# Swapping PSUM banks between the two FFN halves, rounding weights one unit earlier, and regrouping the recurrent-step matmuls

A Trainium2 kernel in raw Bass, reviewed for correctness before it was run.

## The reference

~~~python
import jax, jax.numpy as jnp
from jax import lax
import numpy as np
D_MODEL = 2048
BATCH = 1
SEQ = 256
DEPTH = 1
N_META = 16
EPS = 1e-6
HG_HEADS = 8
HG_KDIM = 128
HG_VDIM = 128
HG_WIDTH_K = HG_HEADS * HG_KDIM
HG_WIDTH_V = HG_HEADS * HG_VDIM
HG_CHUNK = 64
AT_HEADS = 8
AT_HDIM = 128
AT_WIDTH = AT_HEADS * AT_HDIM
IDX_HEADS = 16
IDX_HDIM = 64
IDX_TOPK_MAX = 256
Q_BLOCK = 128
D_FF = 5632
CONV_W = 3
IN_SIZES = (HG_WIDTH_K, HG_WIDTH_K, HG_WIDTH_V, HG_WIDTH_V,
            AT_WIDTH, AT_WIDTH, AT_WIDTH,
            IDX_HEADS * IDX_HDIM, IDX_HDIM, IDX_HEADS,
            D_MODEL, D_MODEL)
D_IN = sum(IN_SIZES)
kernel_name = "hgrn2_dsa_gated_hybrid_block"
def rmsnorm(x, w):
    xf = x.astype(jnp.float32)
    y = xf * lax.rsqrt(jnp.mean(xf * xf, axis=-1, keepdims=True) + EPS)
    return (y * w.astype(jnp.float32)).astype(x.dtype)
def split_cols(z, sizes):
    offs = []
    acc = 0
    for s in sizes[:-1]:
        acc += s
        offs.append(acc)
    return jnp.split(z, offs, axis=-1)
def hgrn2_mix(q_raw, f_raw, i_raw, g_raw, lb, norm_w):
    B, T, _ = q_raw.shape
    f32 = jnp.float32
    H, dk, dv, C = HG_HEADS, HG_KDIM, HG_VDIM, HG_CHUNK
    q = jax.nn.silu(q_raw.astype(f32))
    z = f_raw.astype(f32)
    lbf = lb.astype(f32)
    lf = jnp.log(lbf + (1.0 - lbf) * jax.nn.sigmoid(z))
    kc = (1.0 - lbf) * jax.nn.sigmoid(-z)
    v = i_raw.astype(f32)
    pad = (-N_META) % C
    Tp = T + pad
    N = Tp // C
    def to_chunks(a, d):
        a = jnp.pad(a, ((0, 0), (pad, 0), (0, 0)))
        return a.reshape(B, N, C, H, d).transpose(1, 0, 3, 2, 4)
    mask = jnp.tril(jnp.ones((C, C), dtype=bool))
    def step(S, inp):
        qc, kcc, vc, lfc = inp
        b = jnp.cumsum(lfc, axis=2)
        o_inter = jnp.einsum('bhtd,bhde->bhte', qc * jnp.exp(b), S)
        diff = b[:, :, :, None, :] - b[:, :, None, :, :]
        decay = jnp.exp(jnp.where(mask[None, None, :, :, None], diff, -jnp.inf))
        A = jnp.einsum('bhtd,bhtsd,bhsd->bhts', qc, decay, kcc)
        o = o_inter + jnp.einsum('bhts,bhse->bhte', A, vc)
        b_last = b[:, :, -1:, :]
        S = jnp.exp(b_last[:, :, 0, :])[..., None] * S + jnp.einsum(
            'bhsd,bhse->bhde', kcc * jnp.exp(b_last - b), vc)
        return S, o
    S0 = jnp.zeros((B, H, dk, dv), f32)
    _, o = lax.scan(step, S0, (to_chunks(q, dk), to_chunks(kc, dk),
                               to_chunks(v, dv), to_chunks(lf, dk)))
    o = o.transpose(1, 0, 3, 2, 4).reshape(B, Tp, H, dv)[:, pad:]
    o = rmsnorm(o, norm_w) * jax.nn.silu(g_raw.astype(f32).reshape(B, T, H, dv))
    return o.reshape(B, T, H * dv).astype(q_raw.dtype)
def causal_dwconv(u, w, b):
    Cn = u.shape[-1]
    y = lax.conv_general_dilated(u, w[:, None, :].astype(u.dtype), window_strides=(1,),
                                 padding=[(CONV_W - 1, 0)],
                                 dimension_numbers=('NWC', 'WIO', 'NWC'),
                                 feature_group_count=Cn)
    return y + b.astype(u.dtype)
def dsa_mix(q, k, v, qi, ki, wi, topk):
    B, T, _ = q.shape
    f32 = jnp.float32
    q = q.reshape(B, T, AT_HEADS, AT_HDIM)
    k = k.reshape(B, T, AT_HEADS, AT_HDIM)
    v = v.reshape(B, T, AT_HEADS, AT_HDIM)
    qi = qi.reshape(B, T, IDX_HEADS, IDX_HDIM)
    wi = wi * (IDX_HEADS ** -0.5)
    nb = -(-T // Q_BLOCK)
    Tq = nb * Q_BLOCK
    def blocks(a):
        a = jnp.pad(a, [(0, 0), (0, Tq - T)] + [(0, 0)] * (a.ndim - 2))
        return a.reshape((B, nb, Q_BLOCK) + a.shape[2:]).swapaxes(0, 1)
    key_pos = jnp.arange(T)
    gather = jax.vmap(lambda a, i: a[i])
    def block(inp):
        bi, qb, qib, wib = inp
        qpos = bi * Q_BLOCK + jnp.arange(Q_BLOCK)
        causal = key_pos[None, :] <= qpos[:, None]
        s_idx = jnp.einsum('bqhd,bsd->bqhs', qib, ki) * (IDX_HDIM ** -0.5)
        score = jnp.einsum('bqh,bqhs->bqs', wib, jax.nn.relu(s_idx)).astype(f32)
        score = jnp.where(causal[None], score, -jnp.inf)
        _, sel = lax.top_k(score, topk)
        valid = sel <= qpos[None, :, None]
        k_sel = gather(k, sel)
        v_sel = gather(v, sel)
        logits = jnp.einsum('bqhd,bqkhd->bqhk', qb, k_sel).astype(f32) * (AT_HDIM ** -0.5)
        logits = jnp.where(valid[:, :, None, :], logits, -jnp.inf)
        p = jax.nn.softmax(logits, axis=-1).astype(v.dtype)
        return jnp.einsum('bqhk,bqkhd->bqhd', p, v_sel)
    out = lax.map(block, (jnp.arange(nb), blocks(q), blocks(qi), blocks(wi)))
    return out.swapaxes(0, 1).reshape(B, Tq, AT_WIDTH)[:, :T]
def setup_inputs(seed: int = 0) -> dict:
    key = jax.random.key(seed)
    ks = jax.random.split(key, 20)
    nrm = jax.random.normal
    f32 = jnp.float32
    def gain(k, shape):
        return 1.0 + 0.02 * nrm(k, shape, f32)
    return {
        "x": nrm(ks[0], (BATCH, SEQ, D_MODEL), f32),
        "meta_tokens": nrm(ks[1], (N_META, D_MODEL), f32),
        "attn_norm_w": gain(ks[2], (DEPTH, D_MODEL)),
        "w_in": nrm(ks[3], (DEPTH, D_MODEL, D_IN), f32) * D_MODEL ** -0.5,
        "hgrn_lb_logits": 0.5 * nrm(ks[4], (DEPTH + 1, HG_WIDTH_K), f32),
        "hgrn_norm_w": gain(ks[5], (DEPTH, HG_VDIM)),
        "idx_k_norm_w": gain(ks[6], (DEPTH, IDX_HDIM)),
        "w_branch_hgrn": nrm(ks[7], (DEPTH, HG_WIDTH_V, D_MODEL), f32) * HG_WIDTH_V ** -0.5,
        "w_branch_dsa": nrm(ks[8], (DEPTH, AT_WIDTH, D_MODEL), f32) * AT_WIDTH ** -0.5,
        "w_out": nrm(ks[9], (DEPTH, D_MODEL, D_MODEL), f32) * D_MODEL ** -0.5,
        "ffn_norm_w": gain(ks[10], (DEPTH, D_MODEL)),
        "w_ffn_gate": nrm(ks[11], (DEPTH, D_MODEL, D_FF), f32) * D_MODEL ** -0.5,
        "w_ffn_up": nrm(ks[12], (DEPTH, D_MODEL, D_FF), f32) * D_MODEL ** -0.5,
        "ffn_conv_w": nrm(ks[13], (DEPTH, CONV_W, D_FF), f32) * CONV_W ** -0.5,
        "ffn_conv_b": 0.01 * nrm(ks[14], (DEPTH, D_FF), f32),
        "w_ffn_down": nrm(ks[15], (DEPTH, D_FF, D_MODEL), f32) * D_FF ** -0.5,
        "final_norm_w": gain(ks[16], (D_MODEL,)),
    }
def reference(x, meta_tokens, attn_norm_w, w_in, hgrn_lb_logits, hgrn_norm_w, idx_k_norm_w,
              w_branch_hgrn, w_branch_dsa, w_out, ffn_norm_w, w_ffn_gate, w_ffn_up,
              ffn_conv_w, ffn_conv_b, w_ffn_down, final_norm_w):
    B, L, _ = x.shape
    topk = min(IDX_TOPK_MAX, L // 4)
    meta = jnp.broadcast_to(meta_tokens.astype(x.dtype)[None], (B, N_META, D_MODEL))
    h = jnp.concatenate([meta, x], axis=1)
    lbs = jnp.cumsum(jax.nn.softmax(hgrn_lb_logits.astype(jnp.float32), axis=0), axis=0)
    for l in range(DEPTH):
        u = rmsnorm(h, attn_norm_w[l])
        z = u @ w_in[l]
        hq, hf, hi, hg, aq, ak, av, iq, ik, iw, ga, gb = split_cols(z, IN_SIZES)
        y_h = hgrn2_mix(hq, hf, hi, hg, lbs[l], hgrn_norm_w[l])
        y_a = dsa_mix(aq, ak, av, iq, rmsnorm(ik, idx_k_norm_w[l]), iw, topk)
        m = (jax.nn.sigmoid(ga) * (y_h @ w_branch_hgrn[l])
             + jax.nn.sigmoid(gb) * (y_a @ w_branch_dsa[l]))
        h = h + m @ w_out[l]
        u = rmsnorm(h, ffn_norm_w[l])
        a = causal_dwconv(u @ w_ffn_gate[l], ffn_conv_w[l], ffn_conv_b[l])
        h = h + (jax.nn.silu(a) * (u @ w_ffn_up[l])) @ w_ffn_down[l]
    return rmsnorm(h, final_norm_w)[:, N_META:]
_drawn_inputs = setup_inputs
def setup_inputs(seed=0):
    import zlib
    import numpy as np
    out = dict(_drawn_inputs(seed))
    spreads = {}
    factors = {'attn_norm_w': 2.87,
     'hgrn_lb_logits': 2.773,
     'hgrn_norm_w': 6.902,
     'idx_k_norm_w': 3.861,
     'ffn_norm_w': 3.937,
     'ffn_conv_b': 28.5,
     'final_norm_w': 8.42}
    for name, (base, spread) in spreads.items():
        noise = np.random.default_rng([zlib.crc32(name.encode()), seed]).standard_normal(out[name].shape)
        drawn = base * np.exp(spread * noise) if base else spread * noise
        out[name] = __import__('jax').numpy.asarray(drawn.astype(out[name].dtype))
    for name, factor in factors.items():
        out[name] = (out[name] * factor).astype(out[name].dtype)
    return out
~~~

## The kernel before

This version passed the check below.

Parts that the change does not touch are left out, as marked.

~~~python
from contextlib import ExitStack
import concourse.bass as bass
from concourse import mybir
F32 = mybir.dt.float32
F32R = mybir.dt.float32r
ACT = mybir.ActivationFunctionType
ALU = mybir.AluOpType
AX = mybir.AxisListType
ds = bass.ds
P = 128
D = 2048
KT = D // P
META, SEQ = 16, 256
T = META + SEQ
T0 = META - 2
TQ = T - T0
HEADS = 8
FF = 5632
FT = FF // P
FH = FT // 2
CH = 16
NC = T // CH
IDXH = 16
TOPK = 64
EPS = 1e-6
SCALE = float(P) ** -0.5
BIG = 2.0 ** 100
FUTURE = -2.0 ** 126
TAKEN = -2.0 ** 127
U_IQ = 0
U_KI = U_IQ + 8
U_QFI = U_KI + 2
U_GATE = U_QFI + 24
U_ATT = U_GATE + 32
U_G = U_ATT + 24
U_MERGE = U_G + 8
U_OUT = U_MERGE + 16
U_FF = U_OUT + 16
U_DOWN = U_FF + 2 * FH
U_FF2 = U_DOWN + FH
U_DOWN2 = U_FF2 + 2 * FH
U_END = U_DOWN2 + FH
C_HQ, C_HG, C_AQ, C_IQ, C_IK, C_IW, C_GA, C_GB = 0, 3072, 4096, 7168, 8192, 8256, 8272, 10320
V_ATTN, V_FFN, V_LB0, V_LB1, V_HGN, V_IDXK, V_CB = 0, 16, 32, 40, 48, 49, 50
V_A = 94
V_C0, V_C1, V_B = 0, 44, 88
V_C2, V_FIN, V_C = 0, 44, 60
ZB = HEADS * T * 4
class Steps:
    def __init__(self, sem):
        self.sem, self.base, self.per, self.i, self.j = sem, 0, 0, None, 0
    def enter(self, i, per):
        self.base, self.i, self.per, self.j = self.base + self.j, i, per, 0
    def leave(self, times):
        assert self.j == self.per, (self.j, self.per)
        self.base, self.i, self.j = self.base + self.per * times, None, 0
    def value(self):
        return self.base + self.j if self.i is None else self.i * self.per + (self.base + self.j)
    def link(self, eng, ins):
        ins.then_inc(self.sem, 1)
        self.j += 1
        eng.wait_ge(self.sem, self.value())
def hybrid_block(nc, x, meta_tokens, attn_norm_w, w_in, hgrn_lb_logits, hgrn_norm_w, idx_k_norm_w,
# ... lines 64 to 66 left out
    with ctx:
        SLAB = 212832
        ctx.enter_context(nc.sbuf_tensor("slab", [P, SLAB // 4], F32))
        ORIGIN = 16512
# ... lines 71 to 81 left out
        UA = 98304
# ... lines 83 to 86 left out
        R = [133120 + ZB * j for j in range(9)]
        BIAS = R[8]
        STG = BIAS + 2304
        CON = STG + 4112
# ... lines 91 to 162 left out
        ps = [ctx.enter_context(nc.psum_tensor(f"ps{i}", [P, 512], F32)) for i in range(8)]
        gate_spill = nc.dram_tensor("gate_spill", (P, 2 * KT, TQ), F32).ap()
        def sem(name):
            return ctx.enter_context(nc.semaphore(name))
# ... lines 167 to 277 left out
        N_PANELS = U_END // 2
# ... lines 279 to 281 left out
        def _(sp):
# ... lines 283 to 294 left out
            for half in range(2):
                sp.dma_start(vec_rows[V_IDXK:V_IDXK + 1, 0, 64 * half:64 * half + 64],
                             idx_k_norm_w).then_inc(vec_in, 16)
            def load(p, slot, source, guarded=True):
                if guarded:
                    sp.wait_ge(lo_ready, 2 * p - 2)
                sp.dma_start(raw[slot][:], source).then_inc(landed[slot], 16)
            def columns(first, count, source, c0):
                with sp.Fori(0, count // 2) as i:
# ... lines 304 to 324 left out
            for half, (u_ff, u_down) in enumerate(((U_FF, U_DOWN), (U_FF2, U_DOWN2))):
                with sp.Fori(0, FH // 2) as i:
                    for b, src in ((0, wg_cols), (1, wu_cols)):
                        load(2 * i + (u_ff // 2 + b), (u_ff // 2 + b) % 2,
                             src[:, :, ds(256 * i + half * FH * P, 256)])
                def down(p, slot, row):
                    sp.wait_ge(lo_ready, 2 * p - 2)
                    sp.dma_start(raw_d[slot], wd_rows[:, row, :]).then_inc(landed[slot], 16)
                first = u_down // 2
                down(first, first % 2, slice(half * FH, half * FH + 2))
# ... lines 335 to 342 left out
        def _(pool):
            steps = Steps(pool_step)
            for tile in (ident, bias2, onehot):
                pool.memset(tile[:], 0.0).then_inc(pool_step, 1)
            pool.memset(ones[:], 1.0).then_inc(consts, 1)
            pool.memset(keep[:], 1.0).then_inc(pool_step, 1)
# ... lines 349 to 378 left out
            pool.wait_ge(spilled[1], 16 * 16)
            def stage(c, slot):
                tok = ds(c * CH, CH)
                pool.tensor_copy(k_st[slot][:], z_k[:, :, tok]).then_inc(staged, 1)
                pool.tensor_copy(v_st[slot][:], z_v[:, :, tok]).then_inc(staged, 1)
                pool.tensor_copy(q_st[slot][:], z_q[:, :, tok]).then_inc(staged, 1)
                pool.tensor_copy(a_st[slot][:], band[:, :, tok]).then_inc(staged, 1)
            for c in range(2):
                stage(c, c)
# ... lines 388 to 400 left out
            with pool.Fori(1, 8) as h:
                pool.wait_ge(logits, h)
                stage_head(h)
            def gate_pair(n, slot):
                pool.dma_start(gates[slot][:], gate_spill[:, :, :].rearrange("p (g k) t -> p g k t", g=2)
                               [:, :, n, :]).then_inc(gate_in[slot], 16)
            pool.wait_ge(o_gated, 1)
            for n in range(4):
                gate_pair(n, n)
            with pool.Fori(1, 4) as i:
                for a in range(4):
                    pool.wait_ge(m_ready, 4 * i + (a - 3))
                    pool.dma_start(gates[a][:], gate_spill[:, :, :].rearrange("p (g k) t -> p g k t", g=2)
                                   [:, :, ds(4 * i + a, 1), :].rearrange("p g k t -> p g (k t)"))\
                        .then_inc(gate_in[a], 16)
            def x_panel(slot, cols):
                pool.dma_start(x_st[slot][:, 1:3, :], x_rows[:, :, cols]).then_inc(x_st_in[slot], 16)
                pool.dma_start(x_st[slot][0:META, 0, :], meta_tokens[:, cols]).then_inc(x_st_in[slot], 16)
            def squares(n, tile, last=False):
                pool.wait_ge(out_free, n + 3)
                src = h_res[:, tile, :].rearrange("p a t -> p (a t)")
# ... lines 422 to 441 left out
        def _(pe):
            mm = nc.tensor.matmul
            def products(acc, s, ks, mov_hi, mov_lo, wk=None, first=0, last=KT - 1):
                for k in ks:
                    mm(acc, w_hi[s][:, k, :], mov_hi(k), start=(k == first), stop=False)
                    mm(acc, w_hi[s][:, k, :], mov_lo(k), start=False, stop=False)
                    ins = mm(acc, w_lo[s][:, k, :], mov_hi(k), start=False, stop=(k == last))
                return ins
            def tokens(t0, hi=u_hi, lo=u_lo, end=T):
                return lambda k: hi[:, k, t0:end], lambda k: lo[:, k, t0:end]
            def project(n, s, bank, t0, parts=((0, KT),), between=()):
                pe.wait_ge(lo_ready, n + 1)
                for q, (a, b) in enumerate(parts):
                    ins = products(ps[bank][:, 0:T - t0], s, range(a, b), *tokens(t0))
                    if q == len(parts) - 1:
                        ins.then_inc(projected, 1)
                    if q < len(between):
                        between[q]()
# ... lines 460 to 465 left out
            for k in range(KT):
# ... lines 467 to 473 left out
                ins.then_inc(x_turned, 1)
            pe.wait_ge(ul_ready, KT)
            with pe.Fori(0, 2) as i:
                for u in range(4):
# ... lines 478 to 483 left out
            pe.wait_ge(key_sq, 1)
            mm(ps[2][:, 0:T], ones[:], k_sq[:], start=True, stop=True).then_inc(key_sum, 1)
            pe.wait_ge(z_free, 12)
            for t in range(2):
# ... lines 488 to 509 left out
            with pe.Fori(0, 4) as i:
                for u in range(8):
                    n = U_GATE + u
                    pe.wait_ge(gates_free, 8 * i + (u + 1))
                    project(8 * i + n, n % 4, n % 2, T0)
                    if u == 0:
                        pe.wait_ge(band_taken, i + 1)
                    for s in (2 * u, 2 * u + 1):
                        pe.wait_ge(pair_ready, 16 * i + (s + 1))
                        for a in range(2):
                            o = ps[2 + a][0:CH, 0:T].rearrange("p (c t) -> p c t", t=CH)[:, :, s:CH]
                            r = pairs[s % 2][:, NC * a:NC * a + NC, s:CH]
                            ins = mm(o, onehot[:, 15 - s:31 - s], r, start=(s == 0), stop=(s == CH - 1))
                        ins.then_inc(band_used, 1)
            def turn(k, slot, h0, wait_stage):
                pe.wait_ge(staged, wait_stage)
                for j in range(4):
                    nc.tensor.transpose(ps[2][0:CH, P * j:P * j + P], k_st[slot][:, h0 + j, :], ident[:])
                for j in range(4):
                    ins = nc.tensor.transpose(ps[3][0:CH, P * j:P * j + P], v_st[slot][:, h0 + j, :], ident[:])
                ins.then_inc(turned, 1)
            def step(k, slot, h0, update=True):
                pe.wait_ge(tok_copied, 2 * k + 2)
                pe.wait_ge(state_ready, k + 2)
                for j in range(4):
                    o = ps[5][:, CH * j:CH * j + CH]
                    mm(o, state[:, h0 + j, :], q_st[slot][:, h0 + j, :], start=True, stop=False)
                    ins = mm(o, v_tok[:, j, :], a_st[slot][:, h0 + j, :], start=False, stop=True)
                if update:
                    for j in range(4):
                        ins = mm(ps[4][:, P * j:P * j + P], k_tok[:, j, :], v_tok[:, j, :], start=True, stop=True)
                ins.then_inc(step_done, 1)
            pe.wait_ge(gates_free, 32 + 2)
            with pe.Fori(0, 2) as i:
                k = 0
                for u in range(12):
                    n = U_ATT + u
                    pe.wait_ge(z_free, 12 * i + (n - 32 + 1))
                    def half(k):
                        c = k // 2
                        return 16 * i + k, c % 2, 4 * (k % 2), 32 * i + 4 * (c + 1)
                    kk, slot, h0, st = half(k)
                    turn(kk, slot, h0, st)
                    if u % 3 == 0:
                        k2, slot2, h02, st2 = half(k + 1)
                        def mid(a=(kk, slot, h0), b=(k2, slot2, h02, st2)):
                            step(*a)
                            turn(*b)
                        project(12 * i + n, n % 4, n % 2, 0, ((0, 8), (8, KT)),
# ... lines 559 to 567 left out
            with pe.Fori(0, 2) as i:
                for u in range(4):
# ... lines 570 to 578 left out
                    mm(ps[4][0:2, T:T + CH], qkv_st[:, 0, T0:META], qkv_st[:, 1, 0:CH],
                       start=True, stop=True).then_inc(logits, 1)
                    def turn_p(i=i, u=u):
                        pe.wait_ge(p_ready, 4 * i + (u + 1))
# ... lines 583 to 598 left out
            for h in range(HEADS):
# ... lines 600 to 603 left out
                if h >= 4:
                    pe.wait_ge(o_std, h - 3)
                mm(ps[4 + h % 4][:, 0:TQ], ones[:], o_sq[:, h, :], start=True, stop=True).then_inc(o_sum, 1)
            pe.wait_ge(yh_ready, 1)
            with pe.Fori(0, 4) as i:
                for u in range(4):
# ... lines 610 to 614 left out
                    products(ps[bank + 1][:, 0:TQ], s, range(8, 16), lambda k: ya_hi[:, k - 8, :],
                             lambda k: ya_lo[:, k - 8, :], first=8, last=15).then_inc(projected, 1)
            pe.wait_ge(merge_free, 18)
            pe.wait_ge(m_ready, 16)
            with pe.Fori(0, 4) as i:
                for u in range(4):
                    n = U_OUT + u
                    if u % 2 == 0:
                        pe.wait_ge(x_st_in[u // 2], 32 * i + 32)
                    pe.wait_ge(out_free, 4 * i + (u + 1))
                    bank = 2 + u % 2
                    for t in range(2):
                        nc.tensor.transpose(ps[bank][:, META + P * t:META + P * t + P],
                                            x_st[u // 2][:, 1 + t, P * (u % 2):P * (u % 2) + P], ident[:])
                    nc.tensor.transpose(ps[bank][:, 0:META], x_st[u // 2][0:META, 0, P * (u % 2):P * (u % 2) + P],
                                        ident[0:META, 0:META]).then_inc(xt_turned, 1)
                    pe.wait_ge(lo_ready, 4 * i + (n + 1))
                    products(ps[u % 2][:, 0:TQ], n % 4, range(KT), lambda k: m_hi[:, k, :], lambda k: m_lo[:, k, :])\
                        .then_inc(projected, 1)
            pe.wait_ge(ssq_ready, 1)
            mm(ps[4][:, 0:TQ], ones[:], ssq[:], start=True, stop=True).then_inc(ssq_sum, 1)
            for half, (u_ff, u_down) in enumerate(((U_FF, U_DOWN), (U_FF2, U_DOWN2))):
                if half == 0:
                    pe.wait_ge(out_free, 18)
                    pe.wait_ge(u2l_ready, KT)
                else:
                    pe.wait_ge(down_added, 8)
                with pe.Fori(0, FH // 2) as i:
                    for u in range(4):
                        n = u_ff + u
                        t0, cols = (0, TQ) if u < 2 else (2, SEQ)
                        pe.wait_ge(lo_ready, 4 * i + (n + 1))
                        pe.wait_ge(ff_taken, 4 * i + (2 * FH * half + u + 1))
                        products(ps[u][:, 0:cols], n % 4, range(KT), *tokens(t0, m_hi, m_lo, TQ)).then_inc(projected, 1)
                def down(n, s, u, tile):
                    pe.wait_ge(lo_ready, n + 1)
                    first = isinstance(tile, int) and tile == 0
                    for kk in range(2):
                        t = tile + kk
                        mh, ml = ((hid_hi[:, t, :], hid_lo[:, t, :]) if first else
                                  (hid_hi[:, ds(t, 1), :].rearrange("p a t -> p (a t)"),
                                   hid_lo[:, ds(t, 1), :].rearrange("p a t -> p (a t)")))
                        for g in range(8):
                            acc = ps[4 * u + g // 2][:, SEQ * (g % 2):SEQ * (g % 2) + SEQ]
                            w = 8 * kk + g
                            mm(acc, w_hi[s][:, w, :], mh, start=(first and kk == 0 and g % 2 == 0), stop=False,
                               skip_group_check=True)
                            mm(acc, w_hi[s][:, w, :], ml, start=False, stop=False, skip_group_check=True)
                            ins = mm(acc, w_lo[s][:, w, :], mh, start=False, stop=True, skip_group_check=True)
                    ins.then_inc(projected, 1)
                pe.wait_ge(ff_taken, 2 * FH * (half + 1) + 4)
                pe.wait_ge(hidl_ready, FH * (half + 1))
                for u in range(2):
                    down(u_down + u, (u_down + u) % 4, u, 0)
                with pe.Fori(0, 5) as i:
                    for u in range(4):
                        n = u_down + 2 + u
                        down(4 * i + n, n % 4, u % 2, 4 * i + (2 + 2 * (u // 2)))
            for b in range(8):
                pe.wait_ge(f_sq_ready, b + 1)
                if b == 0:
                    pe.wait_ge(down_added, 16)
                for a in range(2):
                    ins = mm(ps[0][:, 0:SEQ], ones[:], f_sq[b % 2][:, a, :], start=(b + a == 0), stop=(b + a == 8))
                ins.then_inc(f_sum, 1)
            for t in range(2):
                for j in range(4):
                    pe.wait_ge(f_ready, 4 * (j + 1))
                    bank = 4 * t + j
                    if bank == 0:
                        pe.wait_ge(f_std, 1)
                    for k in range(4 * j, 4 * j + 4):
                        ins = nc.tensor.transpose(ps[bank][:, P * (k % 4):P * (k % 4) + P],
                                                  h_res[:, k, 2 + P * t:2 + P * t + P], ident[:])
                    ins.then_inc(f_turned, 1)
        @block.scalar
        def _(act):
# ... lines 692 to 694 left out
            def round_unit(n, m, landed_at):
                if m > 3:
                    act.wait_ge(projected, n - 3)
                if m % 2 == 0:
                    act.wait_ge(landed[(m // 2) % 2], landed_at)
                activation(w_hi[m % 4][:], raw[(m // 2) % 2][:, :, P * (m % 2):P * (m % 2) + P], ACT.Copy)\
                    .then_inc(hi_ready, 1)
            def ahead(n):
                if n + 3 < U_END:
                    round_unit(n + 3, n + 3, landed_by[(n + 3) // 2])
            def pace(n0, per, times):
                out = []
                for u in range(per):
                    units = [n0 + 3 + u + per * t for t in range(times)]
                    if units[-1] >= U_END:
                        return None
                    at = [landed_by[m // 2] for m in units]
                    grows = {b - a for a, b in zip(at, at[1:])}
                    if len(grows) > 1:
                        return None
                    out.append(grows.pop())
                return out
            def loop(n0, per, times, body):
                full = times
                while full > 1 and pace(n0, per, full) is None:
                    full -= 1
                if full > 1:
                    grows = pace(n0, per, full)
                    with act.Fori(0, full) as i:
                        for u in range(per):
                            m = n0 + u + 3
                            body(i, u, lambda m=m, g=grows[u]: round_unit(per * i + m, m, g * i + landed_by[m // 2]))
                for i in range(full if full > 1 else 0, times):
                    for u in range(per):
                        body(i, u, lambda n=n0 + per * i + u: ahead(n))
            act.wait_ge(consts, 6)
            activation(spare[:, 0:1], eps[:], ACT.Copy).then_inc(gates_free, 2)
            activation(spare[:, 1:2], eps[:], ACT.Copy).then_inc(relu_done, 4)
            act.wait_ge(z_free, 2)
            act.wait_ge(x_in, 48)
            for t, rows in enumerate((META, P, P)):
                activation(junk[0:rows, :], x_tok[t][0:rows, :], ACT.Square,
                           accum_out=rstat[0:rows, t:t + 1]).then_inc(x_sum, 1)
                if t < 2:
                    act.wait_ge(x_sum, t + 1)
            act.wait_ge(x_sum, 3)
            activation(rstat[:, 3:6], rstat[:, 0:3], ACT.Sqrt, bias=eps[:], scale=1.0 / D).then_inc(x_std, 1)
            for m in range(3):
                round_unit(m, m, landed_by[m // 2])
            act.wait_ge(vec_ready, 3)
            for k in range(KT):
                act.wait_ge(x_turned, k + 1)
                activation(u_hi[:, k, :], ps[k % 4][:, 0:T], ACT.Copy, scale=vec_a[:, V_ATTN + k:V_ATTN + k + 1])\
                    .then_inc(uh_ready, 1)
            act.wait_ge(lb_diff, 1)
            activation(lb[:, 1:3, :], lb[:, 1:3, :], ACT.Exp).then_inc(lb_exp, 1)
# ... lines 751 to 777 left out
            def gate_unit(i, u, split):
# ... lines 779 to 783 left out
                if u >= 2:
                    act.wait_ge(spilled[b], 64 * i + 16 * (u // 2))
                act.wait_ge(projected, 8 * i + (U_GATE + u + 1))
                activation(gate_st[b][:], ps[(U_GATE + u) % 2][:, 0:TQ], ACT.Copy).then_inc(gates_free, 1)
                act.wait_ge(gates_free, 8 * i + (u + 3))
# ... lines 789 to 802 left out
            def copy_tok(k):
                act.wait_ge(turned, k + 1)
                activation(k_tok[:].rearrange("p a b -> p (a b)"), ps[2][0:CH, :], ACT.Copy).then_inc(tok_copied, 1)
                activation(v_tok[:].rearrange("p a b -> p (a b)"), ps[3][0:CH, :], ACT.Copy).then_inc(tok_copied, 1)
            def att_unit(i, u, split):
                k = 4 * (u // 3) + (0, 2, 3)[u % 3]
# ... lines 809 to 863 left out
            loop(U_OUT, 4, 4, out_unit)
            act.wait_ge(ssq_sum, 1)
            activation(h_rs[:], ps[4][:, 0:TQ], ACT.Sqrt, bias=eps[:], scale=1.0 / D).then_inc(h_std, 1)
            with act.Fori(0, KT // 2) as i:
                for b in range(2):
                    act.wait_ge(u2_ready, 2 * i + (b + 1))
                    settle()
                    activation(m_hi[:, ds(2 * i + b, 1), :].rearrange("p a t -> p (a t)"), u_tmp[b][:], ACT.Copy)\
                        .then_inc(u2h_ready, 1)
            for half, (u_ff, u_down) in enumerate(((U_FF, U_DOWN), (U_FF2, U_DOWN2))):
                def ff_unit(i, u, split, half=half):
                    split()
                    if u < 2:
                        act.wait_ge(ff_taken, 4 * i + (2 * FH * half + u + 5))
                        activation(conv[u][:], conv[u][:], ACT.Silu).then_inc(silu_ready, 1)
                    else:
                        a = u - 2
                        act.wait_ge(ff_taken, 4 * i + (2 * FH * half + u + 5))
                        settle()
                        activation(hid_hi[:, ds(2 * i + a, 1), :].rearrange("p a t -> p (a t)"), conv[a][:], ACT.Copy)\
                            .then_inc(hidh_ready, 1)
                loop(u_ff, 4, FH // 2, ff_unit)
                ahead(u_down)
                ahead(u_down + 1)
                loop(u_down + 2, 4, 5, lambda i, u, split: split())
            for b in range(8):
                act.wait_ge(down_added, 8 + b + 1)
                if b >= 2:
                    act.wait_ge(f_sum, b - 1)
                act_in = h_res[:].rearrange("p (g u) t -> p u g t", u=2)[:, b // 4, 2 * (b % 4):2 * (b % 4) + 2, 2:TQ]
                activation(f_sq[b % 2][:], act_in, ACT.Square).then_inc(f_sq_ready, 1)
            act.wait_ge(f_sum, 8)
            activation(f_rs[:], ps[0][:, 0:SEQ], ACT.Sqrt, bias=eps[:], scale=1.0 / D).then_inc(f_std, 1)
            for t in range(2):
                for j in range(4):
                    act.wait_ge(f_turned, 4 * t + j + 1)
                    activation(out_tok[:, t, 512 * j:512 * j + 512], ps[4 * t + j][:], ACT.Copy).then_inc(f_copied, 1)
        @block.vector
        def _(dve):
            v = nc.vector
            steps = Steps(dve_step)
            link = lambda ins: steps.link(dve, ins)
            def rest(n, m):
                dve.wait_ge(hi_ready, n + 1)
                v.tensor_tensor(w_lo[m % 4][:], raw[(m // 2) % 2][:, :, P * (m % 2):P * (m % 2) + P],
                                w_hi[m % 4][:].bitcast(F32), ALU.subtract).then_inc(lo_ready, 1)
            def ahead(n, m):
                if isinstance(n, int) and n + 3 >= U_END:
                    return
                rest(n + 3, m + 3)
            v.memset(rstat[:], 1.0).then_inc(z_free, 2)
            v.memset(lb[:], 0.0).then_inc(ff_taken, 4)
            v.memset(spare[:, 2:3], 0.0).then_inc(merge_free, 2)
            v.memset(spare[:, 3:4], 0.0).then_inc(out_free, 2)
            v.memset(spare[:, 4:5], 0.0).then_inc(band_taken, 1)
            dve.wait_ge(vec_turned, 1)
            for n, (dst, cols) in enumerate(((vec_a, V_A), (vec_b, V_B), (vec_c, V_C))):
                v.tensor_copy(dst[:], ps[5 + n][:, 0:cols]).then_inc(vec_ready, 1)
            dve.wait_ge(x_sum, 3)
            dve.wait_ge(x_std, 1)
# ... lines 924 to 929 left out
            v.tensor_tensor(lb[:, 1, :], vec_a[:, V_LB0:V_LB0 + 8], lb[:, 0, :], ALU.subtract)
            v.tensor_tensor(lb[:, 2, :], vec_a[:, V_LB1:V_LB1 + 8], lb[:, 0, :], ALU.subtract).then_inc(lb_diff, 1)
            for m in range(3):
                rest(m, m)
# ... lines 934 to 942 left out
            with dve.Fori(0, 2) as i:
                for u in range(4):
                    ahead(4 * i + u, u)
                    dve.wait_ge(projected, 4 * i + (u + 1))
                    v.tensor_copy(iq[:, ds(4 * i + u, 1), :].rearrange("p a t -> p (a t)"), ps[u % 2][:, 0:TQ])\
                        .then_inc(z_free, 1)
            dve.wait_ge(projected, 9)
            v.tensor_copy(k_raw[:], ps[0][:, 0:T]).then_inc(z_free, 1)
            ahead(8, 8)
            dve.wait_ge(projected, 10)
            v.tensor_copy(iw_raw[0:IDXH, :], ps[1][0:IDXH, 0:TQ]).then_inc(z_free, 1)
            dve.wait_ge(key_std, 1)
# ... lines 955 to 958 left out
            v.tensor_scalar(iw_tok[:].rearrange("p a b -> p (a b)"), ps[3][:, 0:32],
                            (IDXH ** -0.5) * (64 ** -0.5), None, ALU.mult).then_inc(key_ready, 1)
            v.memset(score[0][:], 0.0)
            v.memset(score[1][:], 0.0).then_inc(score_added, 2)
            ahead(9, 9)
            with dve.Fori(0, 4) as i:
                for u in range(4):
# ... lines 966 to 972 left out
                    ahead(4 * i + m, m)
                    dve.wait_ge(projected, 4 * i + (m + 1))
                    v.tensor_copy(z_qf[:, ds(4 * i + u, 1), :].rearrange("p a t -> p (a t)"), ps[m % 2][:, 0:T])\
                        .then_inc(z_free, 1)
# ... lines 977 to 980 left out
            for u in range(8):
# ... lines 982 to 984 left out
                if u < 4:
                    top_keys(u // 2, 4)
                    if u % 2:
                        t = u // 2
                        link(v.tensor_scalar(bias[:, t, :], score[t][:], TAKEN, BIG, ALU.is_equal, ALU.mult))
                        v.tensor_scalar(bias[:, t, :], bias[:, t, :], -BIG, None, ALU.add).then_inc(chosen, 1)
                if u == 4:
                    dve.wait_ge(sig_ready, 2)
# ... lines 993 to 1002 left out
                ahead(m, m)
                dve.wait_ge(projected, m + 1)
                v.tensor_copy(z_v[:, u, :], ps[m % 2][:, 0:T]).then_inc(z_free, 1)
            zf = lambda z, i: z[:].rearrange("p h t -> p (h t)")[:, ds(2 * T * i, 2 * T)]\
# ... lines 1007 to 1044 left out
            steps.leave(4)
            v.memset(state[:], 0.0).then_inc(state_ready, 2)
            def advance(k, c, h0, update=True):
                dve.wait_ge(step_done, k + 1)
                o = v.tensor_copy(z_v[:, h0:h0 + 4, ds(c * CH, CH)],
# ... lines 1050 to 1054 left out
                link(v.tensor_tensor(s, s, decay[:, h0:h0 + 4, ds(c, 1)].to_broadcast([P, 4, P]), ALU.mult))
                v.tensor_tensor(s, ps[4][:].rearrange("p (h e) -> p h e", h=4), s, ALU.add).then_inc(state_ready, 1)
            with dve.Fori(0, 2) as i:
                steps.enter(i, 16)
                for u in range(12):
# ... lines 1060 to 1062 left out
                    advance(16 * i + k, 8 * i + k // 2, 4 * (k % 2))
                    dve.wait_ge(projected, 12 * i + (m + 1))
                    v.tensor_copy(z_att[:, ds(12 * i + u, 1), :].rearrange("p a t -> p (a t)"), ps[m % 2][:, 0:T])\
                        .then_inc(z_free, 1)
# ... lines 1067 to 1074 left out
            with dve.Fori(0, 2) as i:
                steps.enter(i, 12)
                for u in range(4):
# ... lines 1078 to 1084 left out
                    link(v.tensor_reduce(stat[0:2, 2:3], probs2[:], AX.X, ALU.max))
                    v.tensor_scalar(stat[:, 0:3], stat[:, 0:3], -1.0, None, ALU.mult).then_inc(max_ready, 1)
                    ahead(4 * i + m, m)
                    dve.wait_ge(exp_done, 12 * i + 3 * (u + 1))
                    link(v.reciprocal(stat[:, 8:11], stat[:, 4:7]))
                    for t in range(2):
                        v.tensor_scalar(probs[:, t, :], probs[:, t, :], stat[:, 8 + t:9 + t], None, ALU.mult)
                    v.tensor_scalar(probs2[:], probs2[:], stat[0:2, 10:11], None, ALU.mult).then_inc(p_ready, 1)
                    dve.wait_ge(projected, 4 * i + (m + 1))
                    v.tensor_copy(z_g[:, ds(4 * i + u, 1), :].rearrange("p a t -> p (a t)"), ps[m % 2][:, 0:TQ])\
                        .then_inc(z_free, 1)
# ... lines 1096 to 1108 left out
            with dve.Fori(0, 4) as i:
                for u in range(4):
                    m = U_MERGE + u
                    ahead(4 * i + m, m)
                    dve.wait_ge(projected, 4 * i + (m + 1))
                    dve.wait_ge(gate_sig, 4 * i + (u + 1))
                    bank = 2 * (u % 2)
# ... lines 1116 to 1126 left out
            with dve.Fori(0, 4) as i:
                for u in range(4):
                    m = U_OUT + u
                    ahead(4 * i + m, m)
                    dve.wait_ge(projected, 4 * i + (m + 1))
                    dve.wait_ge(xt_ready, 4 * i + (u + 1))
                    h = h_res[:, ds(4 * i + u, 1), :].rearrange("p a t -> p (a t)")
                    v.tensor_tensor(h, ps[u % 2][:, 0:TQ], h, ALU.add).then_inc(out_free, 1)
            dve.wait_ge(h_std, 1)
            dve.wait_ge(out_free, 18)
# ... lines 1137 to 1143 left out
                    dve.wait_ge(u2h_ready, 2 * i + (b + 1))
                    v.tensor_tensor(flat(m_lo), u_tmp[b][:], flat(m_hi).bitcast(F32), ALU.subtract)\
                        .then_inc(u2l_ready, 1)
            for half, (u_ff, u_down) in enumerate(((U_FF, U_DOWN), (U_FF2, U_DOWN2))):
                with dve.Fori(0, FH // 2) as i:
                    steps.enter(i, 4)
                    def low(a):
                        dve.wait_ge(hidh_ready, 2 * i + (FH * half + a + 1))
                        j = ds(2 * i + a, 1)
                        v.tensor_tensor(hid_lo[:, j, :].rearrange("p a t -> p (a t)"), conv[a][:],
                                        hid_hi[:, j, :].rearrange("p a t -> p (a t)").bitcast(F32), ALU.subtract)\
                            .then_inc(hidl_ready, 1)
                    for u in range(4):
                        m = u_ff + u
                        ahead(4 * i + m, m)
                        if u == 3:
                            low(0)
                        dve.wait_ge(projected, 4 * i + (m + 1))
                        if u < 2:
                            tap = lambda vec, c: vec[:, ds(2 * i + (c + FH * half + u), 1)]
                            c = conv[u][:]
                            link(v.tensor_scalar(c, ps[u][:, 2:TQ], tap(vec_c, V_C2), tap(vec_a, V_CB),
                                                 ALU.mult, ALU.add))
                            link(v.scalar_tensor_tensor(c, ps[u][:, 1:TQ - 1], tap(vec_b, V_C1), c, ALU.mult, ALU.add))
                            v.scalar_tensor_tensor(c, ps[u][:, 0:TQ - 2], tap(vec_b, V_C0), c, ALU.mult, ALU.add)\
                                .then_inc(ff_taken, 1)
                        else:
                            c = conv[u - 2][:]
                            dve.wait_ge(silu_ready, 2 * i + (FH * half + u - 1))
                            v.tensor_tensor(c, ps[u][:, 0:SEQ], c, ALU.mult).then_inc(ff_taken, 1)
                    low(1)
                steps.leave(FH // 2)
                ahead(u_down, u_down)
                ahead(u_down + 1, u_down + 1)
                full = 5 - half
                with dve.Fori(0, full) as i:
                    for u in range(4):
                        ahead(4 * i + (u_down + 2 + u), u_down + 2 + u)
                for n in range(u_down + 2 + 4 * full, u_down + FH):
                    ahead(n, n)
                dve.wait_ge(projected, u_down + FH)
                for b in range(8):
                    h = h_res[:].rearrange("p (g u) t -> p u g t", u=2)[:, b // 4, 2 * (b % 4):2 * (b % 4) + 2, 2:TQ]
                    v.tensor_tensor(h, ps[b][:].rearrange("p (g t) -> p g t", g=2), h, ALU.add).then_inc(down_added, 1)
            dve.wait_ge(f_std, 1)
            link(v.reciprocal(f_rs[:], f_rs[:]))
            for k in range(KT):
                v.scalar_tensor_tensor(h_res[:, k, 2:TQ], h_res[:, k, 2:TQ], vec_c[:, V_FIN + k:V_FIN + k + 1],
                                       f_rs[:], ALU.mult, ALU.mult).then_inc(f_ready, 1)
_INS = ['x', 'meta_tokens', 'attn_norm_w', 'w_in', 'hgrn_lb_logits', 'hgrn_norm_w', 'idx_k_norm_w',
        'w_branch_hgrn', 'w_branch_dsa', 'w_out', 'ffn_norm_w', 'w_ffn_gate', 'w_ffn_up',
        'ffn_conv_w', 'ffn_conv_b', 'w_ffn_down', 'final_norm_w']
def kernel(**inputs):
    import numpy as np
    import concourse.bacc as bacc
    from concourse.bass_utils import run_bass_kernel_spmd as run
    nc = bacc.Bacc("TRN2", target_bir_lowering=False, num_devices=1)
    arrays, args = {}, []
    for name in _INS:
        a = np.ascontiguousarray(inputs[name])
        arrays[f"in_{name}_dram"] = a
        args.append(nc.dram_tensor(f"in_{name}_dram", a.shape, mybir.dt.from_np(a.dtype), kind="ExternalInput").ap())
    args.append(nc.dram_tensor("out_0_dram", (1, SEQ, D), F32, kind="ExternalOutput").ap())
    hybrid_block(nc, *args)
    r = run(nc, [arrays], core_ids=[0])
    return r.results[0]["out_0_dram"]
~~~

## The change

The change aims to shorten TensorE's stalls where the gate/up products, the down products and the second FFN half meet. The gate/up accumulators move to banks 4-7 in the second half, and the down accumulators swap to match. The first down unit can then start before the last gate/up bank is read, and the second half can start once four banks are drained. ScalarE rounds FFN weights four units ahead instead of three, and the recurrent step issues its four state products before its four value products under a single bank clear.

~~~diff
--- before.py
+++ after.py
@@ -531,11 +531,13 @@
             def step(k, slot, h0, update=True):
                 pe.wait_ge(tok_copied, 2 * k + 2)
                 pe.wait_ge(state_ready, k + 2)
                 for j in range(4):
-                    o = ps[5][:, CH * j:CH * j + CH]
-                    mm(o, state[:, h0 + j, :], q_st[slot][:, h0 + j, :], start=True, stop=False)
-                    ins = mm(o, v_tok[:, j, :], a_st[slot][:, h0 + j, :], start=False, stop=True)
+                    mm(ps[5][:, CH * j:CH * j + CH], state[:, h0 + j, :], q_st[slot][:, h0 + j, :],
+                       start=(j == 0), stop=False, skip_group_check=True)
+                for j in range(4):
+                    ins = mm(ps[5][:, CH * j:CH * j + CH], v_tok[:, j, :], a_st[slot][:, h0 + j, :],
+                             start=False, stop=True, skip_group_check=True)
                 if update:
                     for j in range(4):
                         ins = mm(ps[4][:, P * j:P * j + P], k_tok[:, j, :], v_tok[:, j, :], start=True, stop=True)
                 ins.then_inc(step_done, 1)
@@ -637,36 +639,40 @@
                 if half == 0:
                     pe.wait_ge(out_free, 18)
                     pe.wait_ge(u2l_ready, KT)
                 else:
-                    pe.wait_ge(down_added, 8)
+                    pe.wait_ge(down_added, 4)
                 with pe.Fori(0, FH // 2) as i:
                     for u in range(4):
                         n = u_ff + u
                         t0, cols = (0, TQ) if u < 2 else (2, SEQ)
                         pe.wait_ge(lo_ready, 4 * i + (n + 1))
                         pe.wait_ge(ff_taken, 4 * i + (2 * FH * half + u + 1))
-                        products(ps[u][:, 0:cols], n % 4, range(KT), *tokens(t0, m_hi, m_lo, TQ)).then_inc(projected, 1)
-                def down(n, s, u, tile):
+                        products(ps[4 * half + u][:, 0:cols], n % 4, range(KT), *tokens(t0, m_hi, m_lo, TQ))\
+                            .then_inc(projected, 1)
+                def down(n, s, u, tile, half=half):
                     pe.wait_ge(lo_ready, n + 1)
                     first = isinstance(tile, int) and tile == 0
                     for kk in range(2):
                         t = tile + kk
                         mh, ml = ((hid_hi[:, t, :], hid_lo[:, t, :]) if first else
                                   (hid_hi[:, ds(t, 1), :].rearrange("p a t -> p (a t)"),
                                    hid_lo[:, ds(t, 1), :].rearrange("p a t -> p (a t)")))
                         for g in range(8):
-                            acc = ps[4 * u + g // 2][:, SEQ * (g % 2):SEQ * (g % 2) + SEQ]
+                            acc = ps[4 * ((u + half + 1) % 2) + g // 2][:, SEQ * (g % 2):SEQ * (g % 2) + SEQ]
                             w = 8 * kk + g
                             mm(acc, w_hi[s][:, w, :], mh, start=(first and kk == 0 and g % 2 == 0), stop=False,
                                skip_group_check=True)
                             mm(acc, w_hi[s][:, w, :], ml, start=False, stop=False, skip_group_check=True)
                             ins = mm(acc, w_lo[s][:, w, :], mh, start=False, stop=True, skip_group_check=True)
                     ins.then_inc(projected, 1)
+                if half == 1:
+                    pe.wait_ge(down_added, 8)
+                pe.wait_ge(hidl_ready, FH * half + 2)
+                down(u_down, u_down % 4, 0, 0)
                 pe.wait_ge(ff_taken, 2 * FH * (half + 1) + 4)
+                down(u_down + 1, (u_down + 1) % 4, 1, 0)
                 pe.wait_ge(hidl_ready, FH * (half + 1))
-                for u in range(2):
-                    down(u_down + u, (u_down + u) % 4, u, 0)
                 with pe.Fori(0, 5) as i:
                     for u in range(4):
                         n = u_down + 2 + u
                         down(4 * i + n, n % 4, u % 2, 4 * i + (2 + 2 * (u // 2)))
@@ -713,21 +719,21 @@
                     if len(grows) > 1:
                         return None
                     out.append(grows.pop())
                 return out
-            def loop(n0, per, times, body):
+            def loop(n0, per, times, body, early=0):
                 full = times
-                while full > 1 and pace(n0, per, full) is None:
+                while full > 1 and pace(n0 + early, per, full) is None:
                     full -= 1
                 if full > 1:
-                    grows = pace(n0, per, full)
+                    grows = pace(n0 + early, per, full)
                     with act.Fori(0, full) as i:
                         for u in range(per):
-                            m = n0 + u + 3
+                            m = n0 + early + u + 3
                             body(i, u, lambda m=m, g=grows[u]: round_unit(per * i + m, m, g * i + landed_by[m // 2]))
                 for i in range(full if full > 1 else 0, times):
                     for u in range(per):
-                        body(i, u, lambda n=n0 + per * i + u: ahead(n))
+                        body(i, u, lambda n=n0 + early + per * i + u: ahead(n))
             act.wait_ge(consts, 6)
             activation(spare[:, 0:1], eps[:], ACT.Copy).then_inc(gates_free, 2)
             activation(spare[:, 1:2], eps[:], ACT.Copy).then_inc(relu_done, 4)
             act.wait_ge(z_free, 2)
@@ -881,10 +887,10 @@
                         act.wait_ge(ff_taken, 4 * i + (2 * FH * half + u + 5))
                         settle()
                         activation(hid_hi[:, ds(2 * i + a, 1), :].rearrange("p a t -> p (a t)"), conv[a][:], ACT.Copy)\
                             .then_inc(hidh_ready, 1)
-                loop(u_ff, 4, FH // 2, ff_unit)
-                ahead(u_down)
+                ahead(u_ff)
+                loop(u_ff, 4, FH // 2, ff_unit, early=1)
                 ahead(u_down + 1)
                 loop(u_down + 2, 4, 5, lambda i, u, split: split())
             for b in range(8):
                 act.wait_ge(down_added, 8 + b + 1)
@@ -1161,31 +1167,33 @@
                         dve.wait_ge(projected, 4 * i + (m + 1))
                         if u < 2:
                             tap = lambda vec, c: vec[:, ds(2 * i + (c + FH * half + u), 1)]
                             c = conv[u][:]
-                            link(v.tensor_scalar(c, ps[u][:, 2:TQ], tap(vec_c, V_C2), tap(vec_a, V_CB),
+                            bank = ps[4 * half + u]
+                            link(v.tensor_scalar(c, bank[:, 2:TQ], tap(vec_c, V_C2), tap(vec_a, V_CB),
                                                  ALU.mult, ALU.add))
-                            link(v.scalar_tensor_tensor(c, ps[u][:, 1:TQ - 1], tap(vec_b, V_C1), c, ALU.mult, ALU.add))
-                            v.scalar_tensor_tensor(c, ps[u][:, 0:TQ - 2], tap(vec_b, V_C0), c, ALU.mult, ALU.add)\
+                            link(v.scalar_tensor_tensor(c, bank[:, 1:TQ - 1], tap(vec_b, V_C1), c, ALU.mult, ALU.add))
+                            v.scalar_tensor_tensor(c, bank[:, 0:TQ - 2], tap(vec_b, V_C0), c, ALU.mult, ALU.add)\
                                 .then_inc(ff_taken, 1)
                         else:
                             c = conv[u - 2][:]
                             dve.wait_ge(silu_ready, 2 * i + (FH * half + u - 1))
-                            v.tensor_tensor(c, ps[u][:, 0:SEQ], c, ALU.mult).then_inc(ff_taken, 1)
+                            v.tensor_tensor(c, ps[4 * half + u][:, 0:SEQ], c, ALU.mult).then_inc(ff_taken, 1)
                     low(1)
                 steps.leave(FH // 2)
                 ahead(u_down, u_down)
                 ahead(u_down + 1, u_down + 1)
-                full = 5 - half
-                with dve.Fori(0, full) as i:
+                with dve.Fori(0, 4) as i:
                     for u in range(4):
                         ahead(4 * i + (u_down + 2 + u), u_down + 2 + u)
-                for n in range(u_down + 2 + 4 * full, u_down + FH):
+                for n in range(u_down + 18, u_down + FH):
                     ahead(n, n)
-                dve.wait_ge(projected, u_down + FH)
                 for b in range(8):
+                    if b % 4 == 0:
+                        dve.wait_ge(projected, u_down + FH - 1 + b // 4)
                     h = h_res[:].rearrange("p (g u) t -> p u g t", u=2)[:, b // 4, 2 * (b % 4):2 * (b % 4) + 2, 2:TQ]
-                    v.tensor_tensor(h, ps[b][:].rearrange("p (g t) -> p g t", g=2), h, ALU.add).then_inc(down_added, 1)
+                    bank = ps[(b + 4 * (half + 1)) % 8]
+                    v.tensor_tensor(h, bank[:].rearrange("p (g t) -> p g t", g=2), h, ALU.add).then_inc(down_added, 1)
             dve.wait_ge(f_std, 1)
             link(v.reciprocal(f_rs[:], f_rs[:]))
             for k in range(KT):
                 v.scalar_tensor_tensor(h_res[:, k, 2:TQ], h_res[:, k, 2:TQ], vec_c[:, V_FIN + k:V_FIN + k + 1],
~~~

## The check

The check is the build for the chip, then a run in the instruction-level simulator with its race detector on. The run must end, and the outputs must be finite and agree with the reference within bounds. The ways it can end:

A. it passes
B. a data race: two accesses to the same memory (SBUF, PSUM or DRAM) that nothing orders, a PSUM bank conflict among them
C. a semaphore race: a wait that different increments can meet, or an increment or clear that is not ordered with a wait and can change what the wait sees
D. deadlock or hang: instructions wait on each other for ever, whether the build finds the cycle, the simulator stops, or the run times out
E. NaN or inf turns up in an output or on the way
F. wrong values: finite, but they differ from the reference by more than the check allows
G. a read of memory that was never written or still holds another tile's data, or an access out of bounds
H. the build refuses the kernel: no space, an operand or instruction that the hardware rules do not allow, or a check of the builder such as low-precision accumulation
I. the chip stops the program with an error

## The review, before the run

**Recurrent step, `ps[5]`.** Only `j == 0` carries `start`. By the Trainium skill's "PSUM — Partial Sum Buffer", a first matmul clears the written bits of the whole 2 KiB bank over the quadrants it writes, here all four. `j = 1..3` therefore overwrite their own 16 columns, and the later `v_tok` products add. `down` already relied on the same idiom for odd `g`. Reuse of the bank is still held by `pe.wait_ge(state_ready, k + 2)`. Safe.

**Bank map.**
- Gate/up uses `ps[4 * half + u]`: banks 0-3, then 4-7.
- Down uses `4 * ((u + half + 1) % 2) + g // 2`. Half 0 puts u=0 in 4-7 and u=1 in 0-3; half 1 is the reverse.
- The drain uses `(b + 4 * (half + 1)) % 8` with output parity `b // 4`. Half 0, b=0..3 reads 4-7 and b=4..7 reads 0-3; half 1 reads bank b. Parities agree with the writes.

**Who waits for each bank.**
- Half 0, down u=0 into 4-7: the last reader was the `h_rs` square root on bank 4. It precedes `u2l_ready`, for which PE waits.
- Half 0, down u=1 into 0-3: PE waits `ff_taken` >= 48, which is 4 initial plus 44 reads.
- Half 1, gate/up into 4-7: `down_added` >= 4 covers exactly those banks.
- Half 1, down u=0 into 0-3: `down_added` >= 8. Down u=1 into 4-7: `ff_taken` >= 92.
- The drain waits `u_down + 21`, the count after the last u=0 unit (`u_down + 20`), then `u_down + 22`. The final PE unit writes only the other four banks.

**Hidden tiles.** The first down unit reads tiles 0 and 1, covered by `hidl_ready` >= `FH * half + 2`. DVE raises it after `hidh_ready`, so `hid_hi` is covered too. Units from `u_down + 2` on wait for all 22. Half 1 overwrites tiles only after its own `projected`, which PE raises after half 0's down units.

**Weight ring.**
- `ahead(u_ff)` rounds u_ff+3. The loop rounds u_ff+4 through u_ff+47 = u_down+3. `ahead(u_down + 1)` rounds u_down+4, and the down loop ends at u_ff2+2. Each unit is rounded once, in order.
- Rounding n+4 overwrites slot n%4 after `projected` >= n+1, so unit n has finished.
- The odd units 133 and 199 skip the `landed` wait, but the even unit of the same panel waited earlier. `pace` is evaluated at the shifted start; largest units are 177 and 243.
- DVE's four trips plus `range(u_down + 18, u_down + FH)` still cover all remainders. In half 1 the last is 261, and the guard drops the rest.

**Deadlock.** ACT in unit n now waits for PE unit n. That needs `lo_ready` n+1 (DVE at n-3) and the earlier reads of the bank, none of which needs ACT's current split. The raw panel for n+4 needs `lo_ready` n+2, from DVE at n-2. PE unit u_down needs two hidden tiles and a weight remainder that is already done. At the half change, ACT's unit 200 waits for PE unit 196, which waits for `down_added` 4; DVE raises that after unit 194. No cycle.

**Least trusted place.** In half 1 the first `down_added` signals now come while PE may still run unit 261. ACT then writes `f_sq[0]` and `f_sq[1]`. If these 2 KiB tiles shared bytes with `w_hi[1]`, `w_lo[1]` or hidden tiles 20-21, that would be a race. Their addresses are in omitted lines. Placement over `m_hi`, `m_lo`, `raw`, staging or low hidden tiles is safe, since unit 261 reads none of them. `f_rs` and `out_tok` come after `f_sum`, and PE holds that behind `down_added` 16.

**Numerics.** Products and addends are unchanged; only issue order in `step` and bank addresses move. Shapes and dtypes are as before.

Chances: A 84%, B 7%, C 1%, D 3%, E 0.5%, F 2.5%, G 0.5%, H 1%, I 0.5%.

Forecast: A

## The result

The version passed the check.

## Which parts matter

Each of these was run through the same check:

- the change without its part at lines 535 to 537 (from `o = ps[5][:, CH * j:CH * j + CH]`) of the kernel before: passed the check
- the change without its part at lines 641 to 649 (from `pe.wait_ge(down_added, 8)`) of the kernel before: gave wrong values ("output 0 (1, 256, 2048): relative error 1.183e+00 (under 2e-2 is asked for); farthest at (0, 240, 725): 29.048311233520508 for -15.651840209960938")
- the change without its part at lines 1173 to 1187 (from `v.tensor_tensor(c, ps[u][:, 0:SEQ], c, ALU.mult).then_inc(ff_taken, 1)`) of the kernel before: failed with a data race ("PsumBankConflict: PSUM bank conflict (core 0): PE WRITE(ps4) and the earlier DVE READ(ps4) both use PSUM bank 4, partitions 0-31, and nothing orders them: the earlier instruction is DVE instruction #1034 and engine PE is only synchronized with DVE instructions through #1033. Two engines may not access one 2048-byte PSUM bank within the same 32-partition quadrant at the same time, reads included and whether or not their bytes overlap (here partitions 0-127 on DVE and 0-127 on PE): the bank is one single-ported RAM per partition and the hardware does not a")

## Why

The passing run settles the outcome. The code and the runs with a part left out show which lines carry it.

**Bank swap, writer against reader.** PE writes gate and up products to `ps[4 * half + u]`. DVE reads `bank = ps[4 * half + u]` for the taps and `ps[4 * half + u][:, 0:SEQ]` for the product. With the PE part at lines 641 to 649 left out, PE writes banks 0-3 in half 1 while DVE reads banks 4-7. Every semaphore count still matches and PE waits for all eight drain adds, so no race is reported. DVE takes half 0's old down sums instead, and that run gave relative error 1.183e+00.

**The half change.** PE enters half 1 after `pe.wait_ge(down_added, 4)` and writes banks 4-7. That is enough only because the drain reads `ps[(b + 4 * (half + 1)) % 8]`, so its first four adds in half 0 empty banks 4-7. With the DVE part at lines 1173 to 1187 left out, the drain goes back to `ps[b]` behind one wait, and the up product back to `ps[u]`; the reported conflict is in the drain. The fourth add then empties bank 3 and the fifth reads bank 4, behind a wait that covers only four. The tool reported "PE WRITE(ps4) and the earlier DVE READ(ps4) both use PSUM bank 4".

**Early drain.** The wait `projected, u_down + FH - 1 + b // 4` asks for `u_down + 21` before the first four adds. Unit `u_down + 20` brings that count. It is the last with `u = 0`, so its four banks are final while unit `u_down + 21` still writes the other four. Waiting for one unit fewer would let DVE read a bank that PE is still adding to (not run).

**Early first down unit.** In half 0 it writes banks 4-7, which gate and up do not use. Its data is held by `hidl_ready, FH * half + 2`. The second unit reuses the gate and up banks, so it stays behind `ff_taken`, 48 or 92. In half 1 the first unit needs banks 0-3 drained, and `down_added, 8` gives that. Dropping any of these waits was not run.

**Weight ring.** `ahead(u_ff)` rounds unit u_ff+3. The shifted loop rounds u_ff+4 to u_ff+47, which is u_down+3, and `ahead(u_down + 1)` goes on with u_down+4. Rounding n+4 waits for `projected` n+1, so slot n % 4 is no longer in use. Without `ahead(u_ff)`, one unit of each half would never be rounded and `hi_ready` would fall one behind in each half (not run).

**`step`.** Leaving its regrouping out also passed, so nothing else depends on it. As rewritten, it needs `start=(j == 0)`. A start on each of the four state products would clear the whole bank's bits, and the later value products of `j = 0..2` would overwrite the state terms (not run).

**Not settled.** No run isolates the ScalarE ring shift or the moved `hidl_ready` and `ff_taken` waits. The passing error is not printed, and no timing is shown. The addresses of `f_sq` are in omitted lines. The race detector reported no conflict there, though ACT may now write those tiles while PE runs the last down unit.

## On a chip

The single-clear idiom in `step` and `down` agrees with the Trainium skill's page "PSUM — Partial Sum Buffer", which reports from trn2 silicon that a first matmul clears the bits of the whole bank over the quadrants it writes, and that a later matmul without the flag overwrites where the bit is clear. No run on a chip is shown, so the accuracy there and any gain in time remain open.

## The review in hindsight

The forecast was right. The deciding step was working out three bank formulas together, the one for gate and up, the one for PE's down writes and the one for DVE's drain, and then tying `down_added` >= 4 to "exactly those banks". The two failing runs break that agreement, one from the PE side and one from the DVE side.

The counts of the weight ring were also closed with numbers, through the hand-over from `u_down` to `u_ff2`. The doubt over `f_sq` was a sound one, because its addresses are not printed. The passing run, with the race detector on, raised no conflict there.

One step was terse rather than wrong. For half 0's first down unit the review named the last reader of banks 4-7, on bank 4, and left the earlier reads of banks 5-7 unsaid. In the printed lines those banks last held the `o_sum` results. The lines that read them are omitted, PE waits for `yh_ready` after writing them, and the passing run raised no conflict there.

## What to carry to other kernels

When accumulators swap banks between phases, write the bank formula of every writer and every reader side by side for each phase, because matching semaphore counts do not show that both use the same bank. When a wait is lowered from all reads to some, check that the reader's order empties the wanted banks first. When several accumulation groups are open in one bank under the single-clear idiom, check for each 32-partition quadrant that the first matmul issued there carries the start flag, that no later one does while a group is open, and that the groups use disjoint columns.
